# A change to a kernel

A Trainium2 kernel in raw Bass. Each change is traced through the code before it is run; then its result is given, and at the end why.

## The inputs

From the reference program:

~~~python
D_MODEL = 1024
BATCH = 1
SEQ = 512
DEPTH = 1
GDN_HEADS = 8
GDN_DK = 128
GDN_DV = 128
SSD_HEADS = 16
SSD_HEADDIM = 64
SSD_GROUPS = 2
SSD_STATE = 128
CONV_K = 4
CHUNK = 64
D_FF = 2816
FFN_CONV_K = 3
EPS = 1e-6
GDN_QK = GDN_HEADS * GDN_DK
GDN_V = GDN_HEADS * GDN_DV
SSD_D = SSD_HEADS * SSD_HEADDIM
SSD_BC = SSD_GROUPS * SSD_STATE
SSD_HPG = SSD_HEADS // SSD_GROUPS
MIX_WIDTH = GDN_V + SSD_D
GDN_CONV_CH = 2 * GDN_QK + GDN_V
SSD_CONV_CH = SSD_D + 2 * SSD_BC
IN_SPLITS = (GDN_QK, GDN_QK, GDN_V, GDN_V, GDN_HEADS, GDN_HEADS,
             SSD_D, SSD_D, SSD_BC, SSD_BC, SSD_HEADS)
D_IN_PROJ = sum(IN_SPLITS)
GRID_W = 64
CTX_LEN = 256
N_FOURIER_GROUPS = 4
FOURIER_GROUP_DIM = 128
FOURIER_WIDTH = N_FOURIER_GROUPS * FOURIER_GROUP_DIM
NA_HEADS = 8
HEAD_DIM = 64
NA_WIDTH = NA_HEADS * HEAD_DIM
IN_WIDTH = FOURIER_WIDTH + 3 * NA_WIDTH
WIN_ROWS = 8
WIN_COLS = 16
N_BRANCHES = 2
D_FF_2 = 4 * D_MODEL
ROPE_THETA = 10000.0
NORM_EPS = 1e-6
N_MOD = 6
def setup_inputs(seed=0):
    out = dict(first_inputs(seed))
    for name, value in second_inputs(seed + 1).items():
        if name != "x":
            out[name + "_2"] = value
    return out
def setup_inputs(seed=0):
    import zlib
    import numpy as np
    out = dict(_drawn_inputs(seed))
    spreads = {}
    factors = {'ssd_conv_b': 2.96,
     'ffn_conv_b': 3.436,
     'ctx_2': 4.15,
     'norm1_g_2': 8.0,
     'norm2_g_2': 12.384,
     'q_norm_g_2': 8.0,
     'k_norm_g_2': 8.0,
     'rpb_2': 8.0}
    for name, (base, spread) in spreads.items():
        noise = np.random.default_rng([zlib.crc32(name.encode()), seed]).standard_normal(out[name].shape)
        drawn = base * np.exp(spread * noise) if base else spread * noise
        out[name] = __import__('jax').numpy.asarray(drawn.astype(out[name].dtype))
    for name, factor in factors.items():
        out[name] = (out[name] * factor).astype(out[name].dtype)
    return out
~~~

## The kernel

This version passes the check below. Parts that the changes do not touch are left out, as marked.

~~~python
from contextlib import ExitStack
import concourse.bass as bass
import numpy as np
from concourse import mybir
F32 = mybir.dt.float32
F32R = mybir.dt.float32r
U32 = mybir.dt.uint32
ACT = mybir.ActivationFunctionType
ALU = mybir.AluOpType
AX = mybir.AxisListType
ds = bass.ds
P = 128
T = 512
NT = T // P
D = 1024
KD = D // P
H = 8
HS = 16
PD = 64
CH = 36
Q0, K0, V0, X0, B0, C0 = 0, 8, 16, 24, 32, 34
FF = 22
MF = 32
NADA = 48
EPS = 1e-6
LEVELS = 7
NEG = -1e30
GRID = 64
AH_ = 8
DH = 64
CTX = 256
NKEY = T + CTX
CONV_N = 0
Z_N = CONV_N + CH
WO_N = Z_N + 16
UP_N = WO_N + 16
DN_N = UP_N + 2 * FF + NADA
PR_N = DN_N + FF
GT_N = PR_N + 16
FA_N = GT_N + 16
# ... lines 41 to 43 left out
END_N = M2_N + MF
# ... lines 45 to 70 left out
def transforms():
    i = np.arange(T)
    ang = 2 * np.pi * (np.outer(i, i) % T) / T
    scale = (T * P) ** -0.5
    return np.stack([np.cos(ang) * scale, -np.sin(ang) * scale]).astype(np.float32)
IDENT, UPPER, ONES, NEGM, LEVEL = 0, P, 2 * P, 3 * P, 4 * P
COLMASK = LEVEL + 2 * LEVELS * P
DFT = COLMASK + GRID
COS = DFT + 2 * P
SIN = COS + NT * 32
FLIP = SIN + NT * 32
NCST = FLIP + P
FT_ = 0
X1_ = 0
FF_ = 4096
MR_ = 15360
M_ = CH * T
XN_ = M_
STG_ = M_ + 4096
LVL_ = STG_ + 640
CT_ = LVL_ + 1792
HT_ = CT_ + 1024
WB_ = M_ + 4096
YT_ = WB_ + 1024
F_, QK_, V_ = 4096, 6144, 11264
R1_ = 14336
QT_, KT_, C2_ = 22528, 24576, 27648
MT_ = 6144
M1_ = 4096
ARENA = 28800
QE_, R_, TT_, NM_, PP_, NW_, VN_, SD_, SS_ = (M_ + 1024 * i for i in range(9))
AP_, APT_, AG_, AO_ = R1_, R1_ + 2 * NKEY, R1_ + 4 * NKEY, R1_ + 4 * NKEY + 2048
BANKS = [[(4, 0), (5, 0), (6, 0), (7, 0)],
         [(0, 1), (1, 2), (2, 3), (3, 4), (4, 5), (5, 6)],
         [(6, 7), (7, 8), (0, 9), (1, 10), (2, 11), (3, 12)]]
STAGED = [96, 77, 96, 88, 80]
CONSTS, PARAMS = 2, 22
JK_ = 4096
QS_ = 28224
def program(nc, a, cst, dft, gmod, gpad, out):
    ctx = ExitStack()
    with ctx:
        def sb(name, shape, dt=F32):
            return ctx.enter_context(nc.sbuf_tensor(name, shape, dt))
        S = {}
        def sem(name):
            if name not in S:
                S[name] = ctx.enter_context(nc.semaphore(name))
            return S[name]
        WH = sb("w_high", [P, 2, 1024], F32R)
        WL = sb("w_low", [P, 2, 1024], F32R)
        AH = sb("act_high", [P, 4, 512], F32R)
        AL = sb("act_low", [P, 4, 512], F32R)
        HH = sb("h_high", [P, KD, T], F32R)
        HL = sb("h_low", [P, KD, T], F32R)
        SH = sb("small_w_high", [P, KD, 32], F32R)
        SL = sb("small_w_low", [P, KD, 32], F32R)
        CD4 = sb("cond_parts", [P, KD, 4], F32R)
        RAW = sb("w_raw", [P, 4, 1024])
        C1 = sb("masks", [P, 512])
        LV = sb("level_masks", [P, 2 * LEVELS, P], mybir.dt.uint8)
        PAR = sb("params", [P, 5, P])
        CW = sb("conv_params", [P, 5 * CH])
        A = sb("arena", [P, ARENA])
        PS = ctx.enter_context(nc.psum_tensor("acc", [P, 8, 512], F32))
        PSF = PS[:, :, :].rearrange("p a b -> p (a b)")
        small_at = [0]
        SM = sb("small", [P, 1600])
        def small(*shape):
            n = int(np.prod(shape))
            v = SM[:, small_at[0]:small_at[0] + n]
            small_at[0] += n
            assert small_at[0] <= 1600
            if len(shape) == 2:
                return v.rearrange("p (a b) -> p a b", b=shape[1])
            if len(shape) == 3:
                return v.rearrange("p (a b c) -> p a b c", b=shape[1], c=shape[2])
            return v
        def arena(at, *shape):
            v = A[:, at:at + int(np.prod(shape))]
            if len(shape) == 2:
                return v.rearrange("p (a b) -> p a b", b=shape[1])
            if len(shape) == 3:
                return v.rearrange("p (a b c) -> p a b c", b=shape[1], c=shape[2])
            return v
        IDN, UPR, ONE, NGM = (C1[:, k * P:(k + 1) * P] for k in range(4))
        FLP = UPR
        FT = arena(FT_, CH, T)
        XN = arena(XN_, NT, D)
        STG = arena(STG_, 5, P)
        LVF = arena(LVL_, 2 * LEVELS * P)
        CT = arena(CT_, 2, T)
        HT = arena(HT_, 2, T)
        WB = arena(WB_, D)
        YT = arena(YT_, D)
        X1 = arena(X1_, NT, D)
        FFT = arena(FF_, FF, T)
        MR = A[0:4, MR_:MR_ + 6 * D]
# ... lines 169 to 203 left out
        smax = small(AH_ * NT)
# ... lines 205 to 208 left out
        GT_T = arena(YT_, T)
        ssum = small(AH_ * NT)
        srec = small(AH_ * NT)
# ... lines 212 to 222 left out
        def blocks(eng, n, body, whole=0):
            full = n // 4 - whole
            if full > 1:
                with eng.Fori(0, full) as g:
                    for j in range(4):
                        body(g, j)
            else:
                full = 0
            for g in range(full, (n + 3) // 4):
                for j in range(min(4, n - 4 * g)):
                    body(g, j)
        def up_groups(eng, body):
            with eng.Fori(0, FF // 4) as cg:
                for i in range(4):
                    for j in range(4):
                        body(4 * cg + i, i, j, cg)
            for i in range(FF % 4):
                for j in range(4):
                    body(FF // 4 * 4 + i, i, j, FF // 4)
        def parts(n):
            if n % 4 < 2:
                return [WH[:, n % 2, :], WL[:, n % 2, :]]
            r = slice(2 * (n % 2), 2 * (n % 2) + 2)
            return [v[:, r, :].rearrange("p a b -> p (a b)") for v in (AH, AL)]
        block = ctx.enter_context(nc.Block())
        def up_to(v, n):
            return v.unsqueeze(2).to_broadcast([P, n, P])
        def each(v, n):
            return v.unsqueeze(1).to_broadcast([P, n, v.shape[1]])
        @block.sync
        def _(sp):
            for t in range(NT):
                sp.dma_start(XN[:, t, :], x_rows[t]).then_inc(sem(f"x_in{t}"), 16)
            def load(g, off, src, shape):
                sp.wait_ge(sem("w_low"), 4 * g + off + 1)
                dst = RAW[:, off % 4, :]
                if shape is not None:
                    dst = dst.rearrange("p (k c) -> p k c", c=shape)
                sp.dma_start(dst, src).then_inc(sem(f"w_in{off % 4}"), 16)
            def columns(n0, first, view, w=P, step=1):
                def body(g, j):
                    load(g, n0 + j, view[:, :, ds(first + g * (4 * w) + j * w, w)], w)
                return body
            def rows(n0, view):
                v = view.rearrange("(k p) n -> k p n", p=P)
                def body(g, j):
                    load(g, n0 + j, v[4 * g + j], None)
                return body
            blocks(sp, X0, columns(CONV_N, 0, w_in_v))
            blocks(sp, CH - X0, columns(CONV_N + X0, 5136, w_in_v))
# ... lines 273 to 276 left out
            def up(q, i, j, cg):
                if j < 2:
                    load(q, UP_N + j, w_up_v[:, :, ds(q * P + j * (FF * P), P)], P)
                else:
                    k = 2 * i + j - 2
                    load(q, UP_N + j, ada_rows[k * P:(k + 1) * P, ds(cg * D, D)], None)
# ... lines 283 to 303 left out
        def _(pe):
            def products(out_, wh, wl, xh, xl, start, stop):
                pe.matmul(out_, wh, xh, start=start, stop=False)
                pe.matmul(out_, wh, xl, start=False, stop=False)
                return pe.matmul(out_, wl, xh, start=False, stop=stop)
            def split_ready(g, off):
                pe.wait_ge(sem("w_low"), 4 * g + off + 1 + 4)
            def column_block(g, off, bank, xh, xl, n=T, first=None):
                split_ready(g, off)
                s = off % 2
                for k in range(KD):
                    if first is not None:
                        pe.wait_ge(sem("n_low"), first + k + 1)
                    c = slice(k * P, (k + 1) * P)
                    m = products(PS[:, bank, 0:n], WH[:, s, c], WL[:, s, c], xh[:, k, :], xl[:, k, :],
                                 k == 0, k == KD - 1)
                m.then_inc(sem("w_used"), 1)
# ... lines 321 to 334 left out
                def body(g, j, first=False, last=False):
                    row_block(g, n0 + j, j, a0, first and j == 0, last)
# ... lines 337 to 351 left out
            def turn(job, x, nt, tiles):
                pe.wait_ge(sem("n_x"), tiles + nt)
                for k in range(KD):
                    if 8 * job + k > 3:
                        pe.wait_ge(sem("n_low"), 8 * job + k - 3)
                    for t in range(nt):
                        m = pe.transpose(PS[:, 4 + k % 4, t * P:(t + 1) * P],
                                         x[:, t, k * P:(k + 1) * P], IDN)
                    m.then_inc(sem("n_turned"), 1)
# ... lines 361 to 368 left out
            def conv(g, j):
                pe.wait_ge(sem("conv_step"), 3 * (4 * g + j) + 3)
                column_block(g, CONV_N + j, j, HH, HL,
                             first=0 if isinstance(g, int) and g == 0 else None)
# ... lines 373 to 398 left out
            def four(q):
                return range(4 * q, 4 * q + 4)
            for c in range(NT):
                tc = slice(c * P, (c + 1) * P)
                def tile(at, h):
                    return arena(at + h * P, P)
# ... lines 405 to 522 left out
            def gated(g, j):
                pe.wait_ge(sem("z_step"), 4 * g + j + 1)
                column_block(g, Z_N + j, j, HH, HL)
# ... lines 526 to 535 left out
            def modulation(q, j, k):
                split_ready(q, UP_N + j)
                wh, wl = parts(j)
                for v in range(2):
                    vc = slice(v * 512, (v + 1) * 512)
                    pe.matmul(PS[0:4, 4 + v, :], CD4[:, k, :], wh[:, vc], start=k == 0, stop=False)
                    m = pe.matmul(PS[0:4, 4 + v, :], CD4[:, k, :], wl[:, vc], start=False,
                                  stop=k == KD - 1)
                m.then_inc(sem("w_used"), 1)
            def ffn(q, i, j, cg):
                if j < 2:
                    pe.wait_ge(sem("ffn_step"), 5 * q + [2, 4][j])
                    column_block(q, UP_N + j, j, HH, HL)
                else:
                    if i == 0 and j == 2:
                        pe.wait_ge(sem("mod_rows"), cg + 1)
                    modulation(q, j, 2 * i + j - 2)
# ... lines 553 to 568 left out
            XH = AH[:, :, :].rearrange("p a b -> p (a b)").rearrange("p (k t) -> p k t", t=CTX)
            XL = AL[:, :, :].rearrange("p a b -> p (a b)").rearrange("p (k t) -> p k t", t=CTX)
# ... lines 571 to 590 left out
            CD = arena(C2_ + GRID, 2 * P)
            V12 = arena(R1_, NT, 4, 2 * P)
            CSN = arena(R1_ + 4096, 2, NT, T)
# ... lines 594 to 604 left out
            for gr in range(4):
                for kt in range(NT):
                    for v in range(2):
                        m = pe.matmul(PS[:, 4 + gr, :], V12[:, kt, gr, v * P:(v + 1) * P],
                                      CSN[:, v, kt, :], start=kt == 0 and v == 0,
                                      stop=kt == NT - 1 and v == 1)
                m.then_inc(sem("f_done"), 1)
            QKt = arena(QK_, 10, 4, P)
            for i in range(10):
                pe.wait_ge(sem("qk_ready"), i + 1)
                if i > 3:
                    pe.wait_ge(sem("qk_turned_out"), i - 3)
                for f in range(4):
                    m = pe.transpose(PS[:, i % 4, f * P:(f + 1) * P], QKt[:, i, f, :], IDN)
                m.then_inc(sem("qk_turned"), 1)
            QT = arena(QT_, 4, T)
            KT = arena(KT_, 4, NKEY)
            V = arena(V_, 6, T)
            pe.wait_ge(sem("qk_turned_out"), 10)
            pe.wait_ge(sem("f_out"), 4)
            def scores(i):
                h, t = divmod(i, NT)
                r = slice(DH * (h % 2), DH * (h % 2) + DH)
                if i > 1:
                    pe.wait_ge(sem("at_o_out"), i - 1)
                pe.wait_ge(sem("bias_ready"), h + 1)
                pe.matmul(PS[:, 2 * (i % 2), :], FLP,
                          arena(AG_ + (h % 2) * 1024 + (7 - 2 * t) * GRID, T), start=True, stop=False)
                pe.matmul(PS[:, 2 * (i % 2), :], QT[r, h // 2, t * P:(t + 1) * P], KT[r, h // 2, 0:T],
                          start=False, stop=True)
                pe.matmul(PS[:, 2 * (i % 2) + 1, 0:CTX], QT[r, h // 2, t * P:(t + 1) * P],
                          KT[r, h // 2, T:NKEY], start=True, stop=True).then_inc(sem("at_scores"), 1)
            scores(0)
            for i in range(AH_ * NT):
                if i + 1 < AH_ * NT:
                    scores(i + 1)
                pe.wait_ge(sem("at_exp"), i + 1)
                if i > 1:
                    pe.wait_ge(sem("at_p_out"), 2 * (i - 1))
                for kt in range(6):
                    m = pe.transpose(PS[:, 4 + 2 * (i % 2) + kt // 4, (kt % 4) * P:(kt % 4 + 1) * P],
                                     arena(AP_ + (i % 2) * NKEY + kt * P, P), IDN)
                m.then_inc(sem("at_p_turned"), 1)
                pe.wait_ge(sem("at_p_out"), 2 * (i + 1))
                h = i // NT
                for kt in range(6):
                    m = pe.matmul(PS[:, 2 * (i % 2) + 1, 384:384 + DH],
                                  arena(APT_ + (i % 2) * NKEY + kt * P, P),
                                  V[:, kt, h * DH:(h + 1) * DH], start=kt == 0, stop=kt == 5)
                m.then_inc(sem("at_o"), 1)
            pe.wait_ge(sem("at_o_out"), AH_ * NT)
            for f in range(4):
                for t in range(NT):
                    m = pe.transpose(PS[:, 4 + f, t * P:(t + 1) * P],
                                     arena(AO_ + t * 512 + f * P, P), IDN)
                m.then_inc(sem("at_turned"), 1)
            def gate(g, j):
                pe.wait_ge(sem("gate_out"), 4 * g + j + 1)
                column_block(g, GT_N + j, j, HH, HL)
            blocks(pe, 16, gate)
            pe.wait_ge(sem("at_turned_out"), 4)
            pe.wait_ge(sem("gate_out"), 20)
            for b in range(4):
                for v in range(2):
                    n = FA_N + 2 * b + v
                    split_ready(0, n)
                    if b == 0:
                        pe.wait_ge(sem("branch_low"), 4 * (v + 1))
                    for mm in range(2):
                        if v == 0 and b:
                            pe.wait_ge(sem("merge_out"), 2 * b + mm - 1)
                        for k in range(4):
                            wc = slice(k * 256 + mm * P, k * 256 + mm * P + P)
                            xh = HH[:, k, :] if v else AH[:, k, :]
                            xl = HL[:, k, :] if v else AL[:, k, :]
                            m = products(PS[:, 2 * mm + v, :], WH[:, n % 2, wc], WL[:, n % 2, wc],
                                         xh, xl, k == 0, k == 3)
# ... lines 682 to 685 left out
            def mlp(g, j):
                pe.wait_ge(sem("mlp_out"), 4 * g + j + 1)
                column_block(g, M1_N + j, j, HH, HL,
                             first=32 if isinstance(g, int) and g == 0 and j == 0 else None)
            for j in range(4):
                mlp(0, j)
# ... lines 692 to 697 left out
        def _(act):
# ... lines 699 to 701 left out
            def par(dst, src):
                act.dma_start(dst, src).then_inc(sem("params_in"), 16)
            def as_rows(name, taps=False):
                v = a[name][0]
                return v.rearrange("k (t p) -> (k t) p", p=P) if taps else v.rearrange("(t p) -> t p", p=P)
# ... lines 707 to 728 left out
            def split(g, off):
                act.wait_ge(sem(f"w_in{off % 4}"), 16 * g + 16 * (off // 4 + 1))
                act.wait_ge(sem("w_used"), 4 * g + off + 1)
                f(WH[:, off % 2, :], RAW[:, off % 4, :], ACT.Copy).then_inc(sem("w_high"), 1)
            def used(g, off):
                act.wait_ge(sem("w_used"), 4 * g + off + 1 + 2)
            def act_split(g, j, a0, n0, src):
                act.wait_ge(sem("w_used"), 4 * g + j + n0 - 4 + 1 + 2)
                f(AH[:, (a0 + j) % 4, :], src[:, 4 * g + j, :], ACT.Copy).then_inc(sem("a_high"), 1)
            def norm(job, x, nt, tiles, ready):
                for t in range(nt):
                    if len(ready) == 2:
                        act.wait_ge(sem(ready[0]), ready[1] + t)
                    else:
                        act.wait_ge(sem(f"{ready[0]}{t}"), 16)
                    junk = arena(JK_, NT, D) if job in (0, 3) else XN
                    f(junk[:, t, :], x[:, t, :], ACT.Square,
                      accum_out=sumsq[:, tiles + t:tiles + t + 1]).then_inc(sem("n_square"), 1)
            def norm_high(job, nt):
                hh = HH if job != 3 else AH[:, :, :].rearrange("p a b -> p (a b)")\
                    .rearrange("p (k t) -> p k t", t=CTX)
                for k in range(KD):
                    act.wait_ge(sem("n_value"), 8 * job + k + 1)
                    f(hh[:, k, :], HT[:, k % 2, 0:nt * P], ACT.Copy).then_inc(sem("n_high"), 1)
            def down(n0, a0, n, src, ready):
                for j in range(2):
                    act.wait_ge(sem(ready[0]), ready[1](j))
                    act_split(0, j, a0, n0, src)
                def body(g, j):
                    if not isinstance(g, int) or 4 * g + j + 2 < n:
                        act.wait_ge(sem(ready[0]), ready[1](4 * g + j + 2))
                        act_split(g + (j + 2) // 4, (j + 2) % 4, a0, n0, src)
                    if not isinstance(g, int) or n0 + 4 * g + j + 2 < END_N:
                        split(g, n0 + j + 2)
                blocks(act, n, body, whole=1)
# ... lines 764 to 768 left out
            act.wait_ge(sem("cond"), 2)
            f(CD4[:, :, 0:2], cond, ACT.Copy).then_inc(sem("small_high"), 1)
            f(SH[:, :, :], small_w, ACT.Copy).then_inc(sem("small_high"), 1)
            split(0, 0)
            split(0, 1)
            norm_high(0, NT)
            def conv(g, j):
                i = 4 * g + j
                split(g, CONV_N + j + 2)
                used(g, CONV_N + j)
                f(CT[:, j % 2, :], PS[:, j, :], ACT.Copy, scale=CW[:, ds(3 * CH + i, 1)])\
                    .then_inc(sem("tap"), 1)
                act.wait_ge(sem("conv_step"), 12 + 3 * i + 3)
                f(FT[:, i, :], CT[:, j % 2, :], ACT.Silu, bias=CW[:, ds(4 * CH + i, 1)])\
                    .then_inc(sem("conv_out"), 1)
# ... lines 784 to 790 left out
            act.wait_ge(sem("sp_abs"), 1)
            f(sp_e, sp_e, ACT.Exp, scale=-1.0).then_inc(sem("sp_exp"), 1)
            f(nega, head_log, ACT.Exp).then_inc(sem("sp_exp"), 1)
            f(beta, proj[:, :, 0:8], ACT.Exp, scale=-1.0).then_inc(sem("sp_exp"), 1)
            act.wait_ge(sem("cum_out"), 1)
            f(ecum, ncum, ACT.Exp, scale=-1.0).then_inc(sem("cum_exp"), 1)
            f(edec, edec, ACT.Exp).then_inc(sem("cum_exp"), 1)
            f(etot, PS[:, 5, 0:96].rearrange("p (a b) -> p a b", b=24), ACT.Exp).then_inc(sem("cum_exp"), 1)
            def four(q):
                return range(4 * q, 4 * q + 4)
            def tiles(at, q):
                return arena(at + q * 512, 512)
            for c in range(NT):
# ... lines 804 to 810 left out
                for level in range(1, LEVELS):
                    u = 2 * (c * (LEVELS - 1) + level - 1) + 1
                    for q in range(2):
# ... lines 814 to 816 left out
                        else:
                            act.wait_ge(sem("d_tnt"), u - 2 + q)
                        f(tiles(PP_, q), PS[:, 2 + q, :], ACT.Copy).then_inc(sem("d_nt_out"), 1)
                for q in range(2):
                    act.wait_ge(sem("d_w"), 2 * c + q + 1)
                    f(tiles(NW_, q), PS[:, 4 + q, :], ACT.Copy, scale=-1.0).then_inc(sem("d_w_out"), 1)
                for q in range(2):
                    act.wait_ge(sem("d_new"), 2 * c + q + 1)
                    f(tiles(VN_, q), PS[:, 6 + q, :], ACT.Copy).then_inc(sem("d_new_out"), 1)
                for q in range(2):
                    act.wait_ge(sem("d_o"), 2 * c + q + 1)
                    f(tiles(PP_, q), tiles(R_, q), ACT.Square).then_inc(sem("d_o_square"), 1)
                for q in range(2):
                    act.wait_ge(sem("d_o_turned"), 2 * c + q + 1)
                    f(FT[:, Q0 + 4 * q:Q0 + 4 * q + 4, tc], PS[:, 6 + q, :].rearrange("p (h t) -> p h t", t=P),
                      ACT.Copy, scale=PAR[:, 1, 68:69]).then_inc(sem("d_o_out"), 1)
                act.wait_ge(sem("s_turned"), c + 1)
                f(arena(NW_, 2 * P), PS[:, 2, 0:2 * P], ACT.Copy).then_inc(sem("s_b_out"), 1)
                for g in range(2):
                    act.wait_ge(sem("s_arg"), 2 * c + g + 1)
# ... lines 837 to 841 left out
                    f(FT[:, X0 + 4 * g:X0 + 4 * g + 4, tc], PS[:, g, :].rearrange("p (h t) -> p h t", t=P),
                      ACT.Copy).then_inc(sem("y_turned_out"), 1)
            act.preload_act_table_set("silu_and_others")
            def gated(g, j):
                split(g, Z_N + j + 2)
                used(g, Z_N + j)
                act.wait_ge(sem("z_step"), 4 * g + j + 1)
                f(arena(R_ + j * T, T), PS[:, j, :], ACT.Silu).then_inc(sem("z_silu"), 1)
            def gated_s(g, j):
                gated(g, j)
                i = 4 * g + j
                act.wait_ge(sem("z_step"), i + 5)
                f(arena(NM_ + i * T, T), FT[:, X0 + i, :], ACT.Square).then_inc(sem("y_square"), 1)
# ... lines 855 to 873 left out
            def squares(n0, count, tiles_):
                used(0, n0 + count - 1)
                for t in range(NT):
                    f(XN[:, t, :], PS[:, 2 * t:2 * t + 2, :].rearrange("p a b -> p (a b)"), ACT.Square,
                      accum_out=sumsq2[:, tiles_ + t:tiles_ + t + 1]).then_inc(sem("p_square"), 1)
            squares(WO_N, 16, 0)
            norm(1, X1, NT, 4, ("x_res", 1))
            norm_high(1, NT)
            act.preload_act_table_set("silu_and_others")
            def up_split(q, j):
                act.wait_ge(sem(f"w_in{j % 4}"), 16 * q + 16 * ((UP_N + j) // 4 + 1))
                act.wait_ge(sem("w_used"), 4 * q + UP_N + j + (0 if j % 4 > 1 else -1))
                f(parts(j)[0], RAW[:, j % 4, :], ACT.Copy).then_inc(sem("w_high"), 1)
            def ffn(q, i, j, cg):
                up_split(q, j + 3)
                if j < 2:
                    used(q, UP_N + j)
                if j == 0:
                    f(CT[:, 0, :], PS[:, 0, :], ACT.Copy, scale=PAR[:, 3, ds(q, 1)])\
                        .then_inc(sem("ffn_tap"), 1)
                    act.wait_ge(sem("ffn_step"), 5 * q + 5 + 2)
                    f(GT_T, CT[:, 0, :], ACT.Silu, bias=PAR[:, 3, ds(q + 44, 1)]).then_inc(sem("ffn_gate"), 1)
                elif j == 1:
                    f(CT[:, 1, :], PS[:, 1, :], ACT.Identity, scale=PAR[:, 3, ds(q + 22, 1)],
                      bias=PAR[:, 3, ds(q + 66, 1)]).then_inc(sem("ffn_tap"), 1)
                elif i == 3 and j == 3:
                    mod_rows(q, j, cg)
            def mod_rows(q, j, cg):
                used(q, UP_N + j)
                f(MR[:, ds(cg * D, D)], PS[0:4, 4:6, :].rearrange("p a b -> p (a b)"), ACT.Copy)\
                    .then_inc(sem("mod_rows"), 1)
# ... lines 905 to 932 left out
            for j in range(4):
                split(0, PR_N + j + 2)
                used(0, PR_N + j)
                f(arena(F_ + j * T, T), PS[:, j, :], ACT.Copy).then_inc(sem("pr_out"), 1)
            for part in range(3):
                for b in range(4):
                    split(0, PR_N + 4 + 4 * part + b + 2)
                used(0, PR_N + 4 + 4 * part + 3)
                for i in range(4 if part == 0 else 6):
                    at = [QK_, QK_ + 4 * T, V_][part] + i * T
                    f(arena(at, T), PS[:, BANKS[part][i][0], :], ACT.Copy).then_inc(sem("pr_out"), 1)
            for i in range(8):
                t, u = divmod(i, 2)
                act.wait_ge(sem("f_mix"), i + 1)
                f(arena(R1_ + t * 1024 + u * 512, 512), PS[:, 2 * (t % 2) + u, :], ACT.Copy)\
                    .then_inc(sem("f_mix_out"), 1)
            for gr in range(4):
                act.wait_ge(sem("f_done"), gr + 1)
                f(arena(F_ + gr * T, T), PS[:, 4 + gr, :], ACT.Copy).then_inc(sem("f_out"), 1)
            QT = arena(QT_, 4, T)
            KT = arena(KT_, 4, NKEY)
            for i in range(10):
                act.wait_ge(sem("qk_turned"), i + 1)
                src = PS[:, i % 4, :].rearrange("p (h t) -> p h t", t=P)
                dst = QT[:, :, i * P:(i + 1) * P] if i < 4 else KT[:, :, (i - 4) * P:(i - 3) * P]
                f(dst, src, ACT.Copy).then_inc(sem("qk_turned_out"), 1)
            act.preload_act_table_set("exp_and_others")
            for i in range(AH_ * NT):
                act.wait_ge(sem("at_max"), i + 1)
                if i > 1:
                    act.wait_ge(sem("at_p_turned"), i - 1)
                b = 2 * (i % 2)
                f(arena(AP_ + (i % 2) * NKEY, NKEY), PSF[:, b * 512:b * 512 + NKEY], ACT.Exp,
                  bias=smax[:, i:i + 1], accum_out=ssum[:, i:i + 1]).then_inc(sem("at_exp"), 1)
                act.wait_ge(sem("at_p_turned"), i + 1)
                if i > 1:
                    act.wait_ge(sem("at_o"), i - 1)
                f(arena(APT_ + (i % 2) * NKEY + T, CTX), PS[:, 5 + 2 * (i % 2), 0:CTX], ACT.Copy)\
                    .then_inc(sem("at_p_out"), 1)
            for t4 in range(4):
                act.wait_ge(sem("at_turned"), t4 + 1)
                f(QT[:, t4, :], PS[:, 4 + t4, :], ACT.Copy).then_inc(sem("at_turned_out"), 1)
            act.preload_act_table_set("sigmoid_and_others")
            def gate(g, j):
                split(g, GT_N + j + 2)
                used(g, GT_N + j)
                f(arena(R1_, 16, T)[:, 4 * g + j, :], PS[:, j, :], ACT.Sigmoid).then_inc(sem("gate_out"), 1)
            for k in range(4):
                f(AH[:, k, :], arena(F_ + k * T, T), ACT.Copy).then_inc(sem("branch_high"), 1)
            blocks(act, 16, gate)
            for k in range(4):
                f(HH[:, k, :], QT[:, k, :], ACT.Copy).then_inc(sem("branch_high"), 1)
            for n in range(8):
                split(0, FA_N + n + 2)
            used(0, W2_N - 1)
            act.wait_ge(sem("gmod_out"), 32)
            act.dma_start(WB, gmod[0:1, :].to_broadcast([P, D])).then_inc(sem("wb_in"), 16)
            down(W2_N, W2_A, 8, arena(MT_, 8, T), ("merge_out", lambda k: k + 1 if isinstance(k, int) else 8))
            act.preload_act_table_set("exp_and_others")
            norm(4, X1, NT, 14, ("x_res", 9))
            act.dma_start(WB, gmod[1:2, :].to_broadcast([P, D])).then_inc(sem("wb_in"), 16)
            norm_high(4, NT)
            def mlp(g, j):
                split(g, M1_N + j + 2)
                used(g, M1_N + j)
                act.wait_ge(sem("mlp_out"), 4 * g + j + 3)
                f(CT[:, j % 2, :], PS[:, j, :], ACT.Relu).then_inc(sem("mlp_relu"), 1)
# ... lines 1000 to 1002 left out
        def _(dve):
            tt, ts, stt = dve.tensor_tensor, dve.tensor_scalar, dve.scalar_tensor_tensor
            own = [0]
            def step(ins):
                own[0] += 1
                ins.then_inc(sem("dve_own"), 1)
                dve.wait_ge(sem("dve_own"), own[0])
# ... lines 1010 to 1019 left out
            def split(g, off):
                dve.wait_ge(sem("w_high"), 4 * g + off + 1)
                tt(WL[:, off % 2, :], RAW[:, off % 4, :], WH[:, off % 2, :].bitcast(F32),
                   ALU.subtract).then_inc(sem("w_low"), 1)
            def used(g, off):
                dve.wait_ge(sem("w_used"), 4 * g + off + 1 + 2)
            def act_split(g, j, a0, src):
                dve.wait_ge(sem("a_high"), 4 * g + j + a0 + 1)
                r = (a0 + j) % 4
                tt(AL[:, r, :], src[:, 4 * g + j, :], AH[:, r, :].bitcast(F32), ALU.subtract)\
                    .then_inc(sem("a_low"), 1)
            def scaled(job, x, xn, nt, tiles):
                for t in range(nt):
                    dve.wait_ge(sem("n_rstd"), tiles + t + 1)
                    ts(xn[:, t, :], x[:, t, :], rstd[:, tiles + t:tiles + t + 1], None, ALU.mult)\
                        .then_inc(sem("n_x"), 1)
# ... lines 1036 to 1040 left out
                def low(k):
                    dve.wait_ge(sem("n_high"), 8 * job + k + 1)
                    tt(hl[:, k, :], HT[:, k % 2, 0:nt * P], hh[:, k, :].bitcast(F32), ALU.subtract)\
                        .then_inc(sem("n_low"), 1)
# ... lines 1045 to 1057 left out
            def down(n0, a0, n, src):
                for j in range(2):
                    act_split(0, j, a0, src)
                def body(g, j):
                    if not isinstance(g, int) or 4 * g + j + 2 < n:
                        act_split(g + (j + 2) // 4, (j + 2) % 4, a0, src)
                    if not isinstance(g, int) or n0 + 4 * g + j + 2 < END_N:
                        split(g, n0 + j + 2)
                blocks(dve, n, body, whole=1)
# ... lines 1067 to 1092 left out
            tt(CD4[:, :, 2:4], cond, CD4[:, :, 0:2].bitcast(F32), ALU.subtract)
            tt(join, IDN[0:4, 0:2], IDN[0:4, 2:4], ALU.add).then_inc(sem("join_ready"), 1)
            tt(SL[:, :, :], small_w, SH[:, :, :].bitcast(F32), ALU.subtract).then_inc(sem("small_low"), 1)
            split(0, 1)
            norm_low(0, NT, lambda k: PAR[:, 1, 60 + k:61 + k])
            def conv(g, j):
                i = 4 * g + j
                split(g, CONV_N + j + 2)
                for k in range(3):
                    lag = k + 1
                    if k == 0:
                        dve.wait_ge(sem("tap"), i + 1)
                    else:
                        dve.wait_ge(sem("conv_step"), 12 + 3 * i + k)
                    o = CT[:, j % 2, lag:T]
                    stt(o, PS[:, j, 0:T - lag], CW[:, ds((3 - lag) * CH + i, 1)], o, ALU.mult, ALU.add)\
                        .then_inc(sem("conv_step"), 1)
# ... lines 1110 to 1129 left out
            step(ts(beta, beta, 1.0, None, ALU.add))
            dve.reciprocal(beta, beta).then_inc(sem("logdec_ready"), 1)
            dve.wait_ge(sem("logdec_ready"), 1)
            dve.wait_ge(sem("cum_done"), 1)
# ... lines 1134 to 1148 left out
            step(tt(rq2, qkr[:, :, 0:8], qkr[:, :, 0:8], ALU.mult))
            ts(rq2, rq2, 1.0 / P, None, ALU.mult).then_inc(sem("scales_ready"), 1)
            dve.wait_ge(sem("scales_ready"), 1)
            dve.wait_ge(sem("levels_in"), 1)
            def four(q):
                return range(4 * q, 4 * q + 4)
            def tiles(at, q):
                return arena(at + q * 512, 4, P)
            def bank(b):
                return PS[:, b, :].rearrange("p (h t) -> p h t", t=P)
            def heads(v, c, q):
                return up_to(v[:, c, 4 * q:4 * q + 4], 4)
            for c in range(NT):
# ... lines 1162 to 1207 left out
                for q in range(2):
# ... lines 1209 to 1211 left out
                    step(tt(oss[:, c, hs], oss[:, c, hs], rq2[:, c, hs], ALU.mult))
                    ts(oss[:, c, hs], oss[:, c, hs], EPS, None, ALU.add).then_inc(sem("o_eps"), 1)
                for q in range(2):
                    hs = slice(4 * q, 4 * q + 4)
# ... lines 1216 to 1220 left out
                def wide(v, lo):
                    return v[:, c, lo:lo + HS].unsqueeze(2).to_broadcast([P, HS, PD])
# ... lines 1223 to 1241 left out
                    def rate(v):
                        return v[:, c, 8 + 8 * g:16 + 8 * g].unsqueeze(2).to_broadcast([P, 8, PD])
                    def whole(b):
                        return PS[:, b, :].rearrange("p (h d) -> p h d", d=PD)
# ... lines 1246 to 1254 left out
            def gated(g, j):
                split(g, Z_N + j + 2)
                dve.wait_ge(sem("z_silu"), 4 * g + j + 1)
                i = 4 * g + j
                src, dst = (X0 + i, X0 + i) if i < 8 else (i - 8, i + 8)
                tt(FT[:, dst, :], FT[:, src, :], arena(R_ + j * T, T), ALU.mult).then_inc(sem("z_step"), 1)
# ... lines 1261 to 1272 left out
            def up_split(q, j):
                dve.wait_ge(sem("w_high"), 4 * q + UP_N + j + 1)
                wh, wl = parts(j)
                tt(wl, RAW[:, j % 4, :], wh.bitcast(F32), ALU.subtract).then_inc(sem("w_low"), 1)
# ... lines 1277 to 1305 left out
            XC = arena(QT_, 2, D)
# ... lines 1307 to 1312 left out
            QK = arena(QK_, 10, AH_, DH)
            COS = arena(C2_ + 320, NT, 2, 16)
            SIN = arena(C2_ + 448, NT, 2, 16)
# ... lines 1316 to 1319 left out
            for i in range(10):
                step(tt(sq, QK[:, i], QK[:, i], ALU.mult))
                step(dve.tensor_reduce(qkss[:, i, :], sq, AX.X, ALU.add))
                ts(qkss[:, i, :], qkss[:, i, :], 1.0 / DH, EPS, ALU.mult, ALU.add).then_inc(sem("qk_ms"), 1)
            for i in range(10):
                gain = qkg[:, 0:DH] if i < 4 else qkg[:, DH:2 * DH]
                dve.wait_ge(sem("qk_rstd"), i + 1)
                step(tt(QK[:, i], QK[:, i], qkrs[:, i, :].unsqueeze(2).to_broadcast([P, AH_, DH]), ALU.mult))
                m = tt(QK[:, i], QK[:, i], gain.unsqueeze(1).to_broadcast([P, AH_, DH]), ALU.mult)
                if i < 8:
                    step(m)
                    v = QK[:, i].rearrange("p h (a s d) -> p h a s d", a=2, s=2)
                    x0, x1 = v[:, :, :, 0, :], v[:, :, :, 1, :]
                    cs, sn = (w[:, i % 4].unsqueeze(1).to_broadcast([P, AH_, 2, 16]) for w in (COS, SIN))
                    a0 = arena(QS_, AH_, 32).rearrange("p h (a d) -> p h a d", a=2)
                    a1 = arena(QS_ + 256, AH_, 32).rearrange("p h (a d) -> p h a d", a=2)
                    tt(a0, x0, sn, ALU.mult)
                    step(tt(a1, x1, sn, ALU.mult))
                    step(tt(x0, x0, cs, ALU.mult))
                    step(tt(x1, x1, cs, ALU.mult))
                    tt(x0, x0, a1, ALU.subtract)
                    m = tt(x1, x1, a0, ALU.add)
                m.then_inc(sem("qk_ready"), 1)
            for i in range(AH_ * NT + 1):
                if i < AH_ * NT:
                    h, t = divmod(i, NT)
                    b = 2 * (i % 2)
                    dve.wait_ge(sem("at_scores"), i + 1)
                    dve.tensor_reduce(smax[:, i:i + 1], PSF[:, b * 512:b * 512 + NKEY], AX.X, ALU.max,
                                      negate=True).then_inc(sem("at_max"), 1)
                if i:
                    k = i - 1
                    h, t = divmod(k, NT)
                    dve.wait_ge(sem("at_p_turned"), k + 1)
                    if k > 1:
                        dve.wait_ge(sem("at_o"), k - 1)
                    dve.tensor_copy(arena(APT_ + (k % 2) * NKEY, T), PS[:, 4 + 2 * (k % 2), :])\
                        .then_inc(sem("at_p_out"), 1)
                    step(dve.reciprocal(srec[:, k:k + 1], ssum[:, k:k + 1]))
                    dve.wait_ge(sem("at_o"), k + 1)
                    ts(arena(AO_ + t * 512 + h * DH, DH), PS[:, 2 * (k % 2) + 1, 384:384 + DH],
                       srec[:, k:k + 1], None, ALU.mult).then_inc(sem("at_o_out"), 1)
            for k in range(4):
                dve.wait_ge(sem("branch_high"), k + 1)
                tt(AL[:, k, :], arena(F_ + k * T, T), AH[:, k, :].bitcast(F32), ALU.subtract)\
                    .then_inc(sem("branch_low"), 1)
            def gate(g, j):
                split(g, GT_N + j + 2)
            blocks(dve, 16, gate)
            for k in range(4):
                dve.wait_ge(sem("branch_high"), k + 5)
                tt(HL[:, k, :], arena(QT_, 4, T)[:, k, :], HH[:, k, :].bitcast(F32), ALU.subtract)\
                    .then_inc(sem("branch_low"), 1)
            G = arena(R1_, 16, T)
            MT = arena(MT_, 8, T)
# ... lines 1375 to 1391 left out
            def mlp(g, j):
                split(g, M1_N + j + 2)
                dve.wait_ge(sem("mlp_relu"), 4 * g + j + 1)
                tt(M1[:, 4 * g + j, :], CT[:, j % 2, :], CT[:, j % 2, :], ALU.mult)\
                    .then_inc(sem("mlp_out"), 1)
# ... lines 1397 to 1402 left out
            def step(ins):
                own[0] += 1
                ins.then_inc(sem("pool_own"), 1)
                pool.wait_ge(sem("pool_own"), own[0])
            def rstds(tiles, n):
                for t in range(tiles, tiles + n):
                    pool.wait_ge(sem("n_square"), t + 1)
                    step(pool.tensor_scalar(meansq[:, t:t + 1], sumsq[:, t:t + 1], 1.0 / D, EPS,
                                            ALU.mult, ALU.add))
                    pool.tensor_tensor(rstd[:, t:t + 1], meansq[:, t:t + 1], half[:, 0:1], ALU.pow)\
                        .then_inc(sem("n_rstd"), 1)
            def rstds2(tiles):
                for t in range(tiles, tiles + 4):
                    pool.wait_ge(sem("p_square"), t + 1)
                    step(pool.tensor_scalar(meansq2[:, t:t + 1], sumsq2[:, t:t + 1], 1.0 / D, EPS,
                                            ALU.mult, ALU.add))
                    pool.tensor_tensor(rstd2[:, t:t + 1], meansq2[:, t:t + 1], half[:, 0:1], ALU.pow)\
                        .then_inc(sem("p_rstd"), 1)
# ... lines 1421 to 1469 left out
NAMES = ["x", "pre_mix_norm", "w_in", "gdn_conv_w", "gdn_a_log", "gdn_dt_bias", "gdn_norm_w",
# ... lines 1471 to 1475 left out
def kernel(**inputs):
# ... lines 1477 to 1480 left out
    for name in NAMES:
        arrays[name] = np.ascontiguousarray(inputs[name])
        a[name] = nc.dram_tensor(name, arrays[name].shape, F32, kind="ExternalInput").ap()
    for name, v in (("constants", constants()), ("transforms", transforms())):
        arrays[name] = v
        a[name] = nc.dram_tensor(name, v.shape, F32, kind="ExternalInput").ap()
    gmod = nc.dram_tensor("modulation_rows", (2, D), F32, kind="Internal").ap()
    gpad = nc.dram_tensor("padded_bias", (AH_, 15, P), F32, kind="Internal").ap()
    out = nc.dram_tensor("result", (1, T, D), F32, kind="ExternalOutput").ap()
# ... lines 1490 to 1492 left out
~~~

## The check

Each version is built for the chip and then run in the instruction-level simulator with its race detector on. The run must end, and the outputs must be finite and agree with the reference within bounds. A version can fail by a data race, a semaphore race, a deadlock, NaN or inf, wrong values, a read of memory that it has not written, or a refusal by the build. The simulator fills memory that was never written with NaN and refuses most reads of bytes that still belong to an earlier tile.

## Change 1, to the kernel above

~~~diff
--- before.py
+++ after.py
@@ -99,7 +99,7 @@
 M1_ = 4096
 ARENA = 28800
 QE_, R_, TT_, NM_, PP_, NW_, VN_, SD_, SS_ = (M_ + 1024 * i for i in range(9))
-AP_, APT_, AG_, AO_ = R1_, R1_ + 2 * NKEY, R1_ + 4 * NKEY, R1_ + 4 * NKEY + 2048
+AP_, AG_, APT_ = QK_, R1_, R1_ + 2048
 BANKS = [[(4, 0), (5, 0), (6, 0), (7, 0)],
          [(0, 1), (1, 2), (2, 3), (3, 4), (4, 5), (5, 6)],
          [(6, 7), (7, 8), (0, 9), (1, 10), (2, 11), (3, 12)]]
@@ -244,6 +244,13 @@
                 return [WH[:, n % 2, :], WL[:, n % 2, :]]
             r = slice(2 * (n % 2), 2 * (n % 2) + 2)
             return [v[:, r, :].rearrange("p a b -> p (a b)") for v in (AH, AL)]
+        def probs(i):
+            return arena(AP_ + (i % 2) * NKEY, NKEY)
+        def probs_t(h):
+            return arena(APT_ + (h % 2) * 6 * T, 6, T)
+        def turned(i):
+            b = i % 2
+            return PS[:, 4 + 2 * b, :], PS[:, 5, b * CTX:(b + 1) * CTX]
         block = ctx.enter_context(nc.Block())
         def up_to(v, n):
             return v.unsqueeze(2).to_broadcast([P, n, P])
@@ -626,7 +633,7 @@
                 h, t = divmod(i, NT)
                 r = slice(DH * (h % 2), DH * (h % 2) + DH)
                 if i > 1:
-                    pe.wait_ge(sem("at_o_out"), i - 1)
+                    pe.wait_ge(sem("at_exp"), i - 1)
                 pe.wait_ge(sem("bias_ready"), h + 1)
                 pe.matmul(PS[:, 2 * (i % 2), :], FLP,
                           arena(AG_ + (h % 2) * 1024 + (7 - 2 * t) * GRID, T), start=True, stop=False)
@@ -634,35 +641,36 @@
                           start=False, stop=True)
                 pe.matmul(PS[:, 2 * (i % 2) + 1, 0:CTX], QT[r, h // 2, t * P:(t + 1) * P],
                           KT[r, h // 2, T:NKEY], start=True, stop=True).then_inc(sem("at_scores"), 1)
+            def values(h):
+                pe.wait_ge(sem("at_main_out"), NT * (h + 1))
+                pe.wait_ge(sem("at_ctx_out"), NT * (h + 1))
+                if h:
+                    pe.wait_ge(sem("at_o_out"), h)
+                r = slice(DH * (h % 2), DH * (h % 2) + DH)
+                for kt in range(6):
+                    m = pe.matmul(PS[r, 7, :], V[:, kt, h * DH:(h + 1) * DH], probs_t(h)[:, kt, :],
+                                  start=kt == 0, stop=kt == 5)
+                m.then_inc(sem("at_o"), 1)
             scores(0)
             for i in range(AH_ * NT):
                 if i + 1 < AH_ * NT:
                     scores(i + 1)
-                pe.wait_ge(sem("at_exp"), i + 1)
+                pe.wait_ge(sem("at_scaled"), i + 1)
                 if i > 1:
-                    pe.wait_ge(sem("at_p_out"), 2 * (i - 1))
+                    pe.wait_ge(sem("at_main_out"), i - 1)
+                    pe.wait_ge(sem("at_ctx_out"), i - 1)
+                main, side = turned(i)
                 for kt in range(6):
-                    m = pe.transpose(PS[:, 4 + 2 * (i % 2) + kt // 4, (kt % 4) * P:(kt % 4 + 1) * P],
-                                     arena(AP_ + (i % 2) * NKEY + kt * P, P), IDN)
+                    o = main[:, kt * P:(kt + 1) * P] if kt < 4 else side[:, (kt - 4) * P:(kt - 3) * P]
+                    m = pe.transpose(o, probs(i)[:, kt * P:(kt + 1) * P], IDN)
                 m.then_inc(sem("at_p_turned"), 1)
-                pe.wait_ge(sem("at_p_out"), 2 * (i + 1))
-                h = i // NT
-                for kt in range(6):
-                    m = pe.matmul(PS[:, 2 * (i % 2) + 1, 384:384 + DH],
-                                  arena(APT_ + (i % 2) * NKEY + kt * P, P),
-                                  V[:, kt, h * DH:(h + 1) * DH], start=kt == 0, stop=kt == 5)
-                m.then_inc(sem("at_o"), 1)
-            pe.wait_ge(sem("at_o_out"), AH_ * NT)
-            for f in range(4):
-                for t in range(NT):
-                    m = pe.transpose(PS[:, 4 + f, t * P:(t + 1) * P],
-                                     arena(AO_ + t * 512 + f * P, P), IDN)
-                m.then_inc(sem("at_turned"), 1)
+                if i and i % NT == 0:
+                    values(i // NT - 1)
+            values(AH_ - 1)
             def gate(g, j):
                 pe.wait_ge(sem("gate_out"), 4 * g + j + 1)
                 column_block(g, GT_N + j, j, HH, HL)
             blocks(pe, 16, gate)
-            pe.wait_ge(sem("at_turned_out"), 4)
             pe.wait_ge(sem("gate_out"), 20)
             for b in range(4):
                 for v in range(2):
@@ -957,21 +965,31 @@
                 dst = QT[:, :, i * P:(i + 1) * P] if i < 4 else KT[:, :, (i - 4) * P:(i - 3) * P]
                 f(dst, src, ACT.Copy).then_inc(sem("qk_turned_out"), 1)
             act.preload_act_table_set("exp_and_others")
+            def side_out(i):
+                h, t = divmod(i, NT)
+                act.wait_ge(sem("at_p_turned"), i + 1)
+                if h > 1:
+                    act.wait_ge(sem("at_o"), h - 1)
+                f(probs_t(h)[:, 4:6, t * P:(t + 1) * P], turned(i)[1].rearrange("p (a b) -> p a b", b=P),
+                  ACT.Copy).then_inc(sem("at_ctx_out"), 1)
+            def head_out(h):
+                act.wait_ge(sem("at_o"), h + 1)
+                r = slice(DH * (h % 2), DH * (h % 2) + DH)
+                f(QT[r, h // 2, :], PS[r, 7, :], ACT.Copy).then_inc(sem("at_o_out"), 1)
             for i in range(AH_ * NT):
                 act.wait_ge(sem("at_max"), i + 1)
                 if i > 1:
                     act.wait_ge(sem("at_p_turned"), i - 1)
                 b = 2 * (i % 2)
-                f(arena(AP_ + (i % 2) * NKEY, NKEY), PSF[:, b * 512:b * 512 + NKEY], ACT.Exp,
-                  bias=smax[:, i:i + 1], accum_out=ssum[:, i:i + 1]).then_inc(sem("at_exp"), 1)
-                act.wait_ge(sem("at_p_turned"), i + 1)
-                if i > 1:
-                    act.wait_ge(sem("at_o"), i - 1)
-                f(arena(APT_ + (i % 2) * NKEY + T, CTX), PS[:, 5 + 2 * (i % 2), 0:CTX], ACT.Copy)\
-                    .then_inc(sem("at_p_out"), 1)
-            for t4 in range(4):
-                act.wait_ge(sem("at_turned"), t4 + 1)
-                f(QT[:, t4, :], PS[:, 4 + t4, :], ACT.Copy).then_inc(sem("at_turned_out"), 1)
+                f(probs(i), PSF[:, b * 512:b * 512 + NKEY], ACT.Exp, bias=smax[:, i:i + 1],
+                  accum_out=ssum[:, i:i + 1]).then_inc(sem("at_exp"), 1)
+                if i:
+                    side_out(i - 1)
+                if i > NT and i % NT == 1:
+                    head_out(i // NT - 1)
+            side_out(AH_ * NT - 1)
+            head_out(AH_ - 1)
+            act.wait_ge(sem("at_o_out"), AH_)
             act.preload_act_table_set("sigmoid_and_others")
             def gate(g, j):
                 split(g, GT_N + j + 2)
@@ -1340,25 +1358,26 @@
                     tt(x0, x0, a1, ALU.subtract)
                     m = tt(x1, x1, a0, ALU.add)
                 m.then_inc(sem("qk_ready"), 1)
-            for i in range(AH_ * NT + 1):
+            for i in range(AH_ * NT + 2):
+                if 0 < i < AH_ * NT + 1:
+                    k = i - 1
+                    dve.wait_ge(sem("at_exp"), k + 1)
+                    step(dve.reciprocal(srec[:, k:k + 1], ssum[:, k:k + 1]))
+                    ts(probs(k), probs(k), srec[:, k:k + 1], None, ALU.mult).then_inc(sem("at_scaled"), 1)
                 if i < AH_ * NT:
-                    h, t = divmod(i, NT)
                     b = 2 * (i % 2)
                     dve.wait_ge(sem("at_scores"), i + 1)
                     dve.tensor_reduce(smax[:, i:i + 1], PSF[:, b * 512:b * 512 + NKEY], AX.X, ALU.max,
                                       negate=True).then_inc(sem("at_max"), 1)
-                if i:
-                    k = i - 1
+                if i > 1:
+                    k = i - 2
                     h, t = divmod(k, NT)
                     dve.wait_ge(sem("at_p_turned"), k + 1)
-                    if k > 1:
-                        dve.wait_ge(sem("at_o"), k - 1)
-                    dve.tensor_copy(arena(APT_ + (k % 2) * NKEY, T), PS[:, 4 + 2 * (k % 2), :])\
-                        .then_inc(sem("at_p_out"), 1)
-                    step(dve.reciprocal(srec[:, k:k + 1], ssum[:, k:k + 1]))
-                    dve.wait_ge(sem("at_o"), k + 1)
-                    ts(arena(AO_ + t * 512 + h * DH, DH), PS[:, 2 * (k % 2) + 1, 384:384 + DH],
-                       srec[:, k:k + 1], None, ALU.mult).then_inc(sem("at_o_out"), 1)
+                    if h > 1:
+                        dve.wait_ge(sem("at_o"), h - 1)
+                    dve.tensor_copy(probs_t(h)[:, 0:4, t * P:(t + 1) * P],
+                                    turned(k)[0].rearrange("p (a b) -> p a b", b=P))\
+                        .then_inc(sem("at_main_out"), 1)
             for k in range(4):
                 dve.wait_ge(sem("branch_high"), k + 1)
                 tt(AL[:, k, :], arena(F_ + k * T, T), AH[:, k, :].bitcast(F32), ALU.subtract)\
~~~

### Trace

1. Hunks in order.
- Offsets: `AP_` becomes `QK_` (6144), `AG_` becomes `R1_` (14336), `APT_` becomes 16384; `AO_` goes.
- Helpers: `probs`, `probs_t`, and `turned`, which puts main tiles in bank 4 or 6 and both side tiles in bank 5.
- PE: `scores` waits on `at_exp`; new `values(h)` writes bank 7; transposes wait on `at_scaled`, `at_main_out`, `at_ctx_out`; the output transposes and the `at_turned_out` wait go.
- ACT: `side_out`, `head_out`, a pipelined exp loop, and a final wait on `at_o_out`.
- DVE: scales the probabilities before the transpose, computes the maxima, and copies main tiles two trips late.

2. Arena bounds. `probs` covers 6144 to 7680, which is `QK[0..2]`. The first exp needs `at_max`, which needs `at_scores`; PE issues those only after `qk_turned_out` 10, so the old readers are finished. `AG_` covers 14336 to 16384. `APT_` covers 16384 + 2·3072 = 22528, exactly `QT_`. No overlap inside the phase.

3. Does the moved bias buffer collide with `V12` (14336 to 18432)? The writer behind `bias_ready` is left out. At its old place, 17408 to 19456, the buffer covered `V12[:, 3]` and the head of `CSN`, both read until the last `f_done` group. The old place therefore already needed the same point in PE order, but the writer's own wait is not printed and is not guessed at. The furthest read is 448 + 512 = 960 words, within 1024.

4. Are the matmul shapes and the feature layout right? In `values`, V gives 128 keys by 64 columns, `probs_t(h)[:, kt, :]` gives 128 keys by 512 tokens, and the output is `PS[r, 7, :]`, 64 by 512, one full bank. Its start partition is 0 or 64, a legal column tile. `head_out` writes `QT[r, h // 2, :]`, so feature h·64+d lands at row d + 64(h%2) of slab h//2. That equals what the removed output transposes produced. Scaling a probability row by `srec` before the product equals scaling the output row after it.

5. First trips. PE issues scores 0 and 1 and waits for `at_scaled` 1. DVE reduces 0; ACT exponentiates tile 0; DVE scales it and reduces 1. PE transposes 0, issues scores 2 (`at_exp` 1) and waits for `at_scaled` 2. ACT exponentiates tile 1, then does `side_out(0)`. DVE scales 1, reduces 2 and copies main 0. PE trip 2 asks for counts 3, 1 and 1, all reachable.

6. Does `values(0)` at trip 4 hang? It needs `at_main_out` 4, the copy of k=3 on DVE trip 5. Before it come scale 4 (`at_exp` 5) and reduce 5 (`at_scores` 6). Scores 5 were issued at the top of PE trip 4, so it proceeds. `at_ctx_out` 4 is `side_out(3)` on ACT trip 4. `head_out(0)` follows on ACT trip 5. The last trips: DVE runs to i=33 and copies main 31; `side_out(31)` makes count 32; `values(7)` needs `at_o_out` 7, and `head_out(6)` ran on ACT trip 29. No cycle.

7. Buffer reuse. `probs(i)` is overwritten after `at_p_turned` i-1, so tile i-2 is out. `probs_t(h)` for h≥2 waits for `at_o` h-1, so `values(h-2)` is done. Score banks 0 to 3 are rewritten after exp of tile i-2, which itself followed the reduce. `QT[r, h // 2]` is overwritten only after `at_o` h+1, beyond all scores of head h; the other half uses other partitions. All closed.

8. Main banks 4 and 6: PE trip i waits for `at_main_out` i-1, so tile i-2 has left its bank. Bank 7: `values(h)` waits for `at_o_out` h, so the preceding head has been read out although its quadrants differ.

9. Is bank 5 equally safe? Even tiles use columns 0 to 255 and odd tiles 256 to 511, on all 128 partitions. PE trip i requires only `at_ctx_out` i-1, meaning `side_out(0)` to `side_out(i-2)`. Nothing there covers `side_out(i-1)`, which reads the other half of the same bank.

10. Can the other wait cover it? `at_scaled` i+1 follows DVE, which follows `at_exp` i+1. On ACT the order is exp i, then `side_out(i-1)`: the copy comes after the increment that frees the chain. Take i=5: exp 5 increments `at_exp` to 6; ACT starts `side_out(4)`, reading columns 0 to 255 of bank 5; DVE scales tile 5 and raises `at_scaled` to 6; PE, with `at_ctx_out` only at 4, may write columns 256 to 511 of bank 5. No semaphore orders that read and write.

11. Do disjoint columns excuse it? The Trainium skill's PSUM page says a TensorE write and a ScalarE read of one bank and quadrant at once raise a collision even at disjoint columns, and that guarding must go by bank and quadrant. Both accesses cover all four quadrants. The replaced code had side tiles in banks 5 and 7, so neighbouring tiles never met.

12. Would timing hide it? Between exp i and the side transposes stand a reciprocal, a 768-wide scale and four main transposes, so an actual overlap is not certain. That is distance, not order: an ACT delay closes it.

13. After the loop. PE enters `gate` after `values(7)`, with DVE and ACT finished with banks 0 to 3. ACT's `at_o_out` 8 wait precedes the `HH` copies, and DVE reads `QT` after `branch_high`. The dropped `at_turned_out` wait is covered by `gate_out` 20 and `branch_low`.

14. Values, space and progress hold on the printed lines. The one open place is bank 5, where `side_out(i-1)` and the transposes of tile i are unordered from i=1 on. The forecast is a PSUM bank conflict, with a pass left possible if only overlapping bytes or actual simultaneous access count.

Verdict before the run: it fails with a data race (chance of passing: 40 in 100).

### Result

The version failed with a data race.

~~~text
PsumBankConflict: PSUM bank conflict (core 0): PE WRITE(acc) and the earlier Activation READ(acc) both use PSUM bank 5, partitions 0-31, and nothing orders them: the earlier instruction is Activation instruction #761 and engine PE is only synchronized with Activation instructions through #760.
Prior Instruction I-7845 : ACT Activation wait:S[at_p_turned]>=1 out=[dt.float32@arena_set+18432:[[28800, 128], [512, 2], [1, 128]]] in=[dt.float32@acc_set+2560:[[4096, 128], [1, 256]], 0, 1, 0] func=ActivationFunctionType.Copy  update:S[at_ctx_out]++1
Current Instruction I-4668 :  PE Matmult out=[dt.float32@acc_set+2816:[[4096, 128], [1, 128]]] in=[dt.float32@masks_set:[[512, 128], [1, 128]], dt.float32@arena_set+7424:[[28800, 128], [1, 128]]] start_tensor_calc=True stop_tensor_calc=True is_transpose=True tile_size=(128, 128) tile_position=(0, 0) 
~~~

## Trying a fix

Steps 9 and 10 found this. The Activation READ at `acc_set+2560` is `side_out(0)`; the PE WRITE at `acc_set+2816` is tile 1's first side transpose. PE must wait for `at_ctx_out` i from i=1; the printed wait is one short and skips that trip.

~~~diff
--- before.py
+++ after.py
@@ -659,5 +659,6 @@
                 if i > 1:
                     pe.wait_ge(sem("at_main_out"), i - 1)
-                    pe.wait_ge(sem("at_ctx_out"), i - 1)
+                if i:
+                    pe.wait_ge(sem("at_ctx_out"), i)
                 main, side = turned(i)
                 for kt in range(6):
~~~

Every earlier bank 5 read now precedes tile i's transposes. `side_out(i-1)` needs only `at_p_turned` i and, from head 2, an earlier `values`, so no cycle appears; `at_scaled` i+1 already required exp i. Banks 4, 6 and 7 and the score banks are guarded on printed lines. The remaining risk is a left-out wait, such as the bias writer's, that still relies on the old counts of `at_o_out` or on the old buffer place. Chance of passing: 83 in 100.

The patched version passed the check.

The pass confirms that the wait for `at_ctx_out` i orders bank 5, and that no left-out wait fails on the new counts or buffer place. The patch cures the fault and keeps the whole change. Standing before the loop over `kt`, it also holds the four main transposes, in bank 4 or 6, behind `side_out(i-1)`, and gives up that overlap. The patched version was not run on a chip.

## Why change 1 failed

The deciding rule is in the message and on the Trainium skill's PSUM page: accesses by two engines must be ordered by bank and quadrant, even at disjoint columns. The original kernel used banks 5 and 7 for alternate side tiles. On a chip, overlapping accesses raise `PSUM_COLLISION` and can return wrong data. A reciprocal, a scale and four main transposes stand between exp i, after which ACT may start the copy, and the side transposes of tile i, so actual overlap depends on timing.

The trace in hindsight. Steps 9 and 10 decided it. The worked trip i = 5 recounts correctly, with `at_ctx_out` at 4. The run stopped at i = 1, the first trip that step 14 named, where the guard `if i > 1` leaves no `at_ctx_out` wait at all.

The result settles the doubt in steps 12 and 14: for the check a missing order is enough, though the columns are disjoint and the accesses need not coincide. Step 3 left open the bias writer's wait, on a left-out line; the patched version passes without a change there.

To carry over. When a change packs two alternating tiles into the same quadrants of one PSUM bank, recount the order between the engines that use them: the write of tile i and another engine's read of tile i-1 must be ordered, one after the other, not only the write after the read of tile i-2, even if their columns are disjoint.
